# A change to a kernel

A Trainium2 kernel in Tile. Each change is traced through the code before it is run; then its result is given, and at the end why.

## The inputs

From the reference program:

~~~python
D_MODEL = 1024
BATCH = 1
SEQ = 512
DEPTH = 2
BLOCK_Q = 128
EPS = 1e-6
NEG_INF = -1e30
ROPE_THETA = 10000.0
MLA_HEADS = 8
MLA_Q_RANK = 256
MLA_KV_RANK = 128
MLA_NOPE = 64
MLA_ROPE = 32
MLA_QK = MLA_NOPE + MLA_ROPE
MLA_V = 64
SB_HEADS = 8
SB_DIM = 64
SB_WIDTH = SB_HEADS * SB_DIM
FOX_HEADS = 16
FOX_DIM = 64
FOX_WIDTH = FOX_HEADS * FOX_DIM
D_FF = ((8 * D_MODEL // 3 + 255) // 256) * 256
EVEN_IN = MLA_Q_RANK + MLA_KV_RANK + MLA_ROPE + 3 * SB_WIDTH
EVEN_OUT = MLA_HEADS * MLA_V + SB_WIDTH
ODD_IN = 3 * FOX_WIDTH + FOX_HEADS
ODD_OUT = FOX_WIDTH
DEPTH_2 = 1
N_MEM = 256
MLSTM_HEADS = 4
MLSTM_HEAD_DIM = D_MODEL // MLSTM_HEADS
MLSTM_DIM = MLSTM_HEADS * MLSTM_HEAD_DIM
MLSTM_CHUNK = 128
CONV_WIDTH = 4
SGU_GROUPS = 8
SGU_GROUP_DIM = D_MODEL // SGU_GROUPS
SGU_DIM = SGU_GROUPS * SGU_GROUP_DIM
SGU_CHUNK = 128
N_BRANCH = 2
IN_WIDTHS = (2 * MLSTM_DIM, MLSTM_DIM, MLSTM_DIM, MLSTM_HEADS, MLSTM_HEADS, SGU_DIM, SGU_DIM, N_BRANCH * D_MODEL)
def setup_inputs(seed=0):
    out = dict(first_inputs(seed))
    for name, value in second_inputs(seed + 1).items():
        if name != "x":
            out[name + "_2"] = value
    return out
def setup_inputs(seed=0):
    import zlib
    import numpy as np
    out = dict(_drawn_inputs(seed))
    spreads = {}
    factors = {'l0_mla_q_a_norm': 3.482,
     'l0_mla_q_norm': 2.677,
     'l0_mla_k_norm': 2.927,
     'norm_mix_g_2': 4.083,
     'b_gate_2': 8.0,
     'conv_b_2': 35.214,
     'mh_norm_g_2': 8.0,
     'sgu_norm_g_2': 5.923,
     'b_s_2': 5.2,
     'norm_x_g_2': 8.0,
     'norm_mem_g_2': 8.0,
     'norm_moe_g_2': 3.078,
     'b_rg_2': 29.988,
     'b_re_2': 19.912,
     'norm_f_g_2': 7.947}
    for name, (base, spread) in spreads.items():
        noise = np.random.default_rng([zlib.crc32(name.encode()), seed]).standard_normal(out[name].shape)
        drawn = base * np.exp(spread * noise) if base else spread * noise
        out[name] = __import__('jax').numpy.asarray(drawn.astype(out[name].dtype))
    for name, factor in factors.items():
        out[name] = (out[name] * factor).astype(out[name].dtype)
    return out
~~~

## The kernel

This version passes the check below. Parts that the changes do not touch are left out, as marked.

~~~python
from contextlib import ExitStack
import concourse.bass as bass
import concourse.tile as tile
from concourse import mybir
F32 = mybir.dt.float32
F32R = mybir.dt.float32r
BF = mybir.dt.bfloat16
I32 = mybir.dt.int32
U32 = mybir.dt.uint32
AF = mybir.ActivationFunctionType
ALU = mybir.AluOpType
AX = mybir.AxisListType
# ... lines 13 to 28 left out
class K:
    def __init__(self, ctx, tc, a, o):
# ... lines 31 to 34 left out
        self.rp = e(tc.tile_pool(name="rp", bufs=1))
        self.wstack = e(ExitStack())
        self.act = self.wstack.enter_context(tc.tile_pool(name="act", bufs=1))
        self.wp = self.wstack.enter_context(tc.tile_pool(name="wp", bufs=1))
        self.tstack = e(ExitStack())
        self.tmp = self.tstack.enter_context(tc.tile_pool(name="tmp", bufs=2))
        self.ps = e(tc.tile_pool(name="ps", bufs=4, space=PSUM))
        self.pt = e(tc.tile_pool(name="pt", bufs=2, space=PSUM))
# ... lines 43 to 58 left out
    def at(self):
        return self.pa.tile([128, 512], F32, name="at", tag="at")
    def mm(self):
        return self.ps.tile([128, 512], F32, name="mm", tag="mm")
    def tr(self):
        return self.pt.tile([128, 512], F32, name="tr", tag="tr")
    def wload(self, src, nk, C, raws=None):
        pieces = self.wpieces(src, nk, C, raws)
        p = next(pieces)
        for n in pieces:
            yield p
            p = n
        yield p
    def wraw(self, src, k0, nk, C, eng=None):
        n = min(max(1, 2048 // C), nk - k0)
        raw = self.rp.tile([128, 2048], F32, name="raw", tag="raw", bufs=2)
        (eng or self.nc.sync).dma_start(raw[:, : n * C].rearrange("p (k c) -> p k c", c=C), src[:, k0:k0 + n, :])
        return raw
    def wpieces(self, src, nk, C, raws=None):
# ... lines 78 to 80 left out
        for k0 in range(0, nk, kb):
            n = min(kb, nk - k0)
            raw = raws.pop(0) if raws else self.wraw(src, k0, nk, C)
            for s0 in range(0, n, max(1, kb // 2)):
                m = min(max(1, kb // 2), n - s0)
                hi = self.wp.tile([128, 1024], F32R, name="whi", tag="whi", bufs=4)
                lo = self.wp.tile([128, 1024], F32R, name="wlo", tag="wlo", bufs=4)
                rr = raw[:, s0 * C:(s0 + m) * C]
                nc.scalar.copy(hi[:, : m * C], rr)
                nc.vector.tensor_tensor(out=lo[:, : m * C], in0=rr, in1=hi[:, : m * C].bitcast(F32), op=ALU.subtract)
                h3 = hi[:, : m * C].rearrange("p (k c) -> p k c", c=C)
                l3 = lo[:, : m * C].rearrange("p (k c) -> p k c", c=C)
                for kk in range(m):
                    out.append((k0 + s0 + kk, h3[:, kk], l3[:, kk]))
                    if kk == m - 1:
                        yield out
# ... lines 97 to 99 left out
        mt(ps, ahi, bhi, start=start, stop=False)
        mt(ps, ahi, blo, start=False, stop=False)
        mt(ps, alo, bhi, start=False, stop=stop)
    def ws(self, *args, **kw):
        for _ in self.ws_steps(*args, **kw):
            pass
    def ws_steps(self, src, nk, C, hT, evac, N=512):
        nj = C // 128
        ps = [None] * nj
        for piece in self.wload(src, nk, C):
            for j in range(nj):
                if piece[0][0] == 0:
                    ps[j] = self.mm()
                for k, hi, lo in piece:
                    bh, bl = hT(k)
                    self.mm3(ps[j][:, :N], hi[:, j * 128:(j + 1) * 128], lo[:, j * 128:(j + 1) * 128], bh, bl, k == 0, k == nk - 1)
                if piece[-1][0] == nk - 1:
                    evac(j, ps[j])
                yield
    def narrow(self, src, hT, evac):
        nc = self.nc
        raw = self.rp.tile([128, 2048], F32, name="raw", tag="raw", bufs=2)[:, :256].rearrange("p (k c) -> p k c", c=32)
        both = self.wp.tile([128, 1024], F32R, name="whi", tag="whi", bufs=4)[:, :512].rearrange("p (k c) -> p k c", c=64)
        nc.sync.dma_start(raw, src)
        nc.scalar.copy(both[:, :, :32], raw)
        nc.vector.tensor_tensor(out=both[:, :, 32:], in0=raw, in1=both[:, :, :32].bitcast(F32), op=ALU.subtract)
        ps = self.mm()
        for k in range(8):
            for n in range(2):
                nc.tensor.matmul(ps[:64, :], both[:, k, :], hT(k)[n], start=k + n == 0, stop=k + n == 8)
        part = self.tmp.tile([128, D], F32, name="xn", tag="xn")[:64, :512]
        nc.scalar.copy(part, ps[:64, :])
        sel = self.tmp.tile([64, 36], F32, name="sel_n", tag="sel_n", bufs=1)
        nc.vector.tensor_reduce(out=sel[:, :32], in_=self.ident[:64, :64].rearrange("p (j f) -> p f j", f=32), op=ALU.add, axis=AX.X)
        nc.vector.tensor_copy(sel[:, 32:], sel[:, 4:8])
        ps = self.mm()
        nc.tensor.matmul(ps[:36, :], sel[:], part, start=True, stop=True)
        evac(0, ps)
    def ts(self, *args, **kw):
        for _ in self.ts_steps(*args, **kw):
            pass
    def ts_steps(self, src, nk, C, hT, evac, nt=4, first=False, last=False, whole=False, fine=False, bank=None, raws=None):
        ps = [None] * nt
        n = -(-nk // 2)
# ... lines 144 to 148 left out
        elif last and n > 2:
            sizes = [1] * (n - 3) + [3]
        pieces = self.wload(src, nk, C, raws)
        for size in sizes:
            group = [kk for _ in range(size) for kk in next(pieces)]
            for t in range(nt):
                if group[0][0] == 0:
                    ps[t] = (bank or self.mm)()
                for k, hi, lo in group:
                    ah, al = hT(k)
                    sl = slice(t * 128, (t + 1) * 128)
                    self.mm3(ps[t][:, :C], ah[:, sl], al[:, sl], hi, lo, k == 0, k == nk - 1)
                    if (whole or fine) and k % 2 and k != group[-1][0]:
                        yield
                if group[-1][0] == nk - 1:
                    evac(t, ps[t])
                yield
    def rstd(self, out, ss, n, act=False):
        nc = self.nc
        w = ss.shape[-1]
        P = ss.shape[0]
# ... lines 170 to 187 left out
    def bcast(self, src, n, name, pool=None, tag=None, eng=None, bufs=1):
        t = (pool or self.tmp).tile([128, n], F32, name=name, tag=tag or name, bufs=bufs)
        (eng or self.nc.gpsimd).dma_start(t[:], bass.AP(tensor=src.tensor, offset=src.offset, ap=[[0, 128], [1, n]]))
        return t
    def norm_tile(self, src, gb, n=D, act=True):
# ... lines 193 to 195 left out
        nc.scalar.activation(xn, src, AF.Square, accum_out=ss[:])
        rs = self.tmp.tile([128, 1], F32, name="rs", tag="rs", bufs=4)
        self.rstd(rs[:], ss[:], n, act)
        nc.vector.scalar_tensor_tensor(xn, src, rs[:], gb, op0=ALU.mult, op1=ALU.mult)
        return xn
    def split_out(self, ps, hi, lo):
        self.nc.scalar.copy(hi, ps)
        self.nc.vector.tensor_tensor(out=lo, in0=ps, in1=hi.bitcast(F32), op=ALU.subtract)
    def to_T(self, src, nk, hi, lo, t):
        nc = self.nc
        for k0 in range(0, nk, 4):
            m = min(4, nk - k0)
            pt = self.tr()
            for k in range(m):
                nc.tensor.transpose(pt[:, k * 128:(k + 1) * 128], src[:, (k0 + k) * 128:(k0 + k + 1) * 128], self.ident[:])
            p3 = pt[:, : m * 128].rearrange("p (k c) -> p k c", c=128)
            self.split_out(p3, hi[:, k0:k0 + m, t * 128:(t + 1) * 128], lo[:, k0:k0 + m, t * 128:(t + 1) * 128])
    def new_T(self, pool=None):
        hi = (pool or self.act).tile([128, 8, 512], F32R, name="hThi", tag="hThi")
        lo = (pool or self.act).tile([128, 8, 512], F32R, name="hTlo", tag="hTlo")
        return hi, lo
    def norm_T(self, gb, pinned=False, pool=None):
        hi, lo = self.new_T(pool)
        nc, xn = self.nc, {}
        if pinned:
            self.nc = Engines(nc, scalar=Pinned(self.nc.scalar, self.tc))
        with self.tc.high_priority(offset=500):
            for t in range(4):
                xn[t] = self.norm_tile(self.x[:, t, :], gb[:])
                if not pinned:
                    self.to_T(xn[t], 8, hi, lo, t)
                elif t > 0:
                    self.to_T(xn[t - 1], 8, hi, lo, t - 1)
            if pinned:
# ... lines 230 to 267 stand in the diff
                            sl = slice(t * 256, (t + 1) * 256)
                            for j in range(4):
                                js = slice(j * 128, (j + 1) * 128)
                                for k in range(8):
                                    bh, bl = hT(k)
                                    self.mm3(ps[j][:, sl], w0[k][0][:, js], w0[k][1][:, js], bh[:, sl], bl[:, sl], k == 0, k == 7)
                                if t == 1:
# ... lines 275 to 286 stand in the diff
                self.nc.vector.tensor_copy(out, src)
            else:
                self.nc.vector.tensor_scalar(out, src, scale, None, op0=ALU.mult)
        else:
            if scale is None:
                self.nc.scalar.copy(out, src)
            else:
                self.nc.scalar.mul(out, src, scale)
    def attn_steps(self, pool, pairs):
        nc = self.nc
        po = {}
        def logits(s):
            kp, q, k = pairs[s // 4][:3]
            i = s % 4
            n = (i + 1) * 128
            out = []
            for h in range(2):
                ps = self.at()
                nc.tensor.matmul(ps[:, :n], q(h)[:kp, i * 128:n], k(h)[:kp, :n], start=True, stop=False)
                nc.tensor.matmul(ps[:, i * 128:n], self.identb[:], self.mask_q[:], start=False, stop=True)
                nm = pool.tile([128, 1], F32, name="nm", tag="nm", bufs=4)
                nc.vector.tensor_reduce(out=nm[:], in_=ps[:, :n], op=ALU.max, axis=AX.X, negate=True)
                p = pool.tile([128, 512], F32, name="p", tag="p", bufs=3)
                l = pool.tile([128, 1], F32, name="l", tag="l", bufs=4)
                nc.scalar.activation(p[:, :n], ps[:, :n], AF.Exp, bias=nm[:], accum_out=l[:])
                nc.vector.reciprocal(l[:], l[:])
                nc.vector.tensor_scalar(p[:, :n], p[:, :n], l[:], None, op0=ALU.mult)
                out.append(p)
            return out
        def turn(s, ps):
            i = s % 4
            out = []
            for h, p in enumerate(ps):
                pt = self.tr()
# ... lines 321 to 324 left out
                self.copy(i + h, pT[:, :n], pt[:, :n])
                out.append(pT)
            return out
        def values(s, pTs):
            v, ohi, olo = pairs[s // 4][3:]
            i = s % 4
            if i == 0:
                po[s // 4] = self.mm()
            o = po[s // 4]
            for h, pT in enumerate(pTs):
                for b in range(i + 1):
                    nc.tensor.matmul(o[h * 64:(h + 1) * 64, i * 128:(i + 1) * 128], v(h, b), pT[:, b * 128:(b + 1) * 128], start=b == 0, stop=b == i)
            if i == 3:
                self.split_out(o[:], ohi, olo)
        n = 4 * len(pairs)
        p = logits(0)
        for s in range(n):
            yield s
            pn = logits(s + 1) if s + 1 < n else None
            yield s
            pT = turn(s, p)
            yield s
            values(s, pT)
            p = pn
    def sb_head(self, pool, q, k, v, po):
        nc = self.nc
        sps = {}
        for kb in (3, 2, 1, 0):
            n = 512 - kb * 128
            z = self.mm()
# ... lines 355 to 362 left out
            if kb < 3:
                nc.tensor.matmul(z[:, 128:256], self.nones[:], sps[kb + 1][:, :128], start=False, stop=False, skip_group_check=True)
            if kb < 2:
                late = sps[3][:, 128:256] if kb else sps[3][:, 256:]
                nc.tensor.matmul(z[:, 256:n], self.nones[:], late, start=False, stop=False, skip_group_check=True)
# ... lines 368 to 372 left out
            if n == 128:
                nc.tensor.matmul(z[:, :n], self.ntri[:], sp[:, :n], start=False, stop=True, skip_group_check=True)
            else:
# ... lines 376 to 378 left out
                nc.vector.tensor_tensor(out=spl[:, :n], in0=sp[:, :n], in1=sph[:, :n].bitcast(F32), op=ALU.subtract)
                nc.tensor.matmul(z[:, :n], self.ntri_r[:], sph[:, :n], start=False, stop=False, skip_group_check=True)
                nc.tensor.matmul(z[:, :n], self.ntri_r[:], spl[:, :n], start=False, stop=True, skip_group_check=True)
# ... lines 382 to 384 left out
            yield
        for kb in range(4):
            nc.tensor.matmul(po[:, kb * 128:], v(kb), sps[kb, "a"][:, :512 - kb * 128], start=kb == 0, stop=kb == 3)
    def sincos(self, pool, pos, keep, act):
# ... lines 389 to 392 left out
        for i, f in enumerate(INV_FREQ):
# ... lines 394 to 413 left out
    def rope(self, pool, x, t, H):
# ... lines 415 to 419 left out
        m = [pool.tile([128, H, 16], F32, name=f"rp{i}", tag=f"rp{i}", bufs=2) for i in range(4)]
# ... lines 421 to 424 left out
        g.tensor_tensor(out=r1, in0=m[0][:], in1=m[1][:], op=ALU.subtract)
        g.tensor_tensor(out=r2, in0=m[2][:], in1=m[3][:], op=ALU.add)
    def heads_T(self, src, H, w, dst, t, scale=None):
        nc = self.nc
        for h0 in range(0, H, 4):
            pt = self.tr()
            m = min(4, H - h0)
            for h in range(m):
                nc.tensor.transpose(pt[:w, h * 128:(h + 1) * 128], src[:, h0 + h, :], self.ident[:])
            self.copy(t, dst[:w, h0:h0 + m, t * 128:(t + 1) * 128], pt[:w, : m * 128].rearrange("p (h c) -> p h c", c=128), scale)
# ... lines 435 to 437 left out
    def even_(self):
        nc, a, tc = self.nc, self.a, self.tc
        ex = tc.tile_pool
# ... lines 441 to 446 left out
        for t in range(4):
# ... lines 448 to 450 left out
            if t in (1, 2):
                raws.append(self.wraw(a["w_a"], 4 * len(raws), 8, 416, sync))
# ... lines 453 to 466 left out
        with ex(name="e_act", bufs=1) as ea:
# ... lines 468 to 473 left out
            with ex(name="e_pre", bufs=1) as ep:
# ... lines 475 to 486 left out
                def ev_a(t, ps):
                    pj = ep.tile([128, 416], F32, name="pj", tag="pj", bufs=2)
                    nc.scalar.copy(pj[:], ps[:, :416])
# ... lines 490 to 495 left out
                self.ts(a["w_a"], 8, 416, hT, ev_a, first=True, raws=raws)
# ... lines 497 to 502 left out
                self.ws(a["w_sbk"], 8, 512, hT, lambda j, ps: self.copy(j, sk[:, j, :], ps[:]))
                turns = []
                for g in range(2):
                    def ev_uq(t, ps):
# ... lines 507 to 511 left out
                        nc.scalar.copy(x[:], p3)
# ... lines 513 to 517 left out
                        turns.append(lambda g=g: self.heads_T(x, 4, 96, mq[:, 4 * g:4 * g + 4], t, 96 ** -0.5))
                    uq = self.ts_steps(a["w_uq"][g], 2, 384, lambda k: (cqh[:, k], cql[:, k]), ev_uq, bank=self.at)
                    def ev_kv(t, ps):
# ... lines 521 to 525 left out
                        nc.scalar.copy(x[:, :, :64], p3)
# ... lines 527 to 533 left out
                        turns.append(lambda g=g: self.heads_T(x, 4, 96, mk[:, 4 * g:4 * g + 4], t))
                    ukv = self.ts_steps(a["w_ukv"][g], 1, 512, lambda k: (ckh[:, k], ckl[:, k]), ev_kv, bank=self.at)
                    if g == 0:
                        fill = self.ws_steps(a["w_sbq"], 8, 512, hT, ev_sq)
                    else:
                        fill = self.ts_steps(a["w_sbv"], 8, 512, hT, lambda t, ps: self.copy(t, sv[:, t, :], ps[:]))
                    for steps in (uq, ukv):
                        for _ in steps:
# ... lines 542 to 553 left out
            with ex(name="e_at", bufs=1) as ep:
                self.mark("e.attn")
                def pair(pr, o=(None, None)):
                    return (96, lambda h: mq[:, 2 * pr + h, :], lambda h: mk[:, 2 * pr + h, :],
                            lambda h, b: mv[:, b, (2 * pr + h) * 64:(2 * pr + h + 1) * 64], *o)
# ... lines 559 to 585 left out
    def odd(self):
# ... lines 587 to 589 left out
        with tc.tile_pool(name="o_act", bufs=1) as oa:
# ... lines 591 to 610 left out
            with tc.tile_pool(name="o_f", bufs=1) as of:
# ... lines 612 to 635 left out
            with tc.tile_pool(name="o_at", bufs=1) as ep:
                qk = {}
                def proj(b):
                    for n in "qk":
                        qk[n, b] = ep.tile([128, 4, 512], F32, name="f" + n, tag="f" + n, bufs=2)
                    def ev(t, ps):
# ... lines 642 to 648 left out
                        hs = slice(b * 4, b * 4 + 4)
                        nc.gpsimd.tensor_copy(x[:, 0:4, 64:65], dec[:, t, hs][:, :, None])
                        nc.gpsimd.tensor_copy(x[:, 4:8, 65:66], ndec[:, t, hs][:, :, None])
                        for i, (n, gg) in enumerate((("q", gq), ("k", gk))):
# ... lines 653 to 656 left out
                            src = pt[:66, :].rearrange("p (h c) -> p h c", c=128)
# ... lines 658 to 662 left out
                def pair(p):
                    b, o = p // 2, p % 4
                    oh, ol = (oh1, ol1) if p < 4 else (oh2, ol2)
                    return (66, lambda h: qk["q", b][:, 2 * (p % 2) + h, :], lambda h: qk["k", b][:, 2 * (p % 2) + h, :],
                            lambda h, kb: v[:, kb, (2 * p + h) * 64:(2 * p + h + 1) * 64], oh[:, o], ol[:, o])
# ... lines 668 to 682 left out
    def mixer(self):
# ... lines 684 to 689 left out
        with tc.tile_pool(name="m_act", bufs=1) as ma:
# ... lines 691 to 694 left out
            C = ma.tile([128, 4, 2, 257], F32, name="C", tag="C")
# ... lines 696 to 710 left out
            with tc.tile_pool(name="m_if", bufs=1) as mi:
# ... lines 712 to 733 left out
                def ev_if(j, ps):
# ... lines 735 to 743 left out
                    for c in range(4):
                        sl = slice(c * 128, (c + 1) * 128)
# ... lines 746 to 748 left out
                    for c in range(4):
                        sl = slice(c * 128, (c + 1) * 128)
# ... lines 751 to 939 left out
    def cross(self, n1, n2, n3):
        nc, a, tc = self.nc, self.a, self.tc
        tt = nc.vector.tensor_tensor
        with tc.tile_pool(name="x_act", bufs=1) as xa:
# ... lines 944 to 1003 left out
    def piece(self):
# ... lines 1005 to 1013 left out
        t = pool.tile([128, 2048], F32, name="raw", tag=tag, bufs=n)[:].rearrange("p (a b) -> p a b", a=2)
        p, r = self.order[self.next_piece - 1]
        src = self.a["e_w13"][p, r] if r < 8 else self.a["e_w2"][p, r - 8] if p < 15 else self.a["e_w2_last"][r - 8]
        self.nc.sync.dma_start(t.rearrange("p a b -> p (a b)"), src.rearrange("p a b -> p (a b)") if r < 8 else src.rearrange("p f h c -> p (f h c)"))
        self.pieces.append(t)
    def expert_regs(self, j):
        sl = lambda b: self.regs[0:1, b:b + 16][:, bass.ds(j, 1)]
        sp = [mybir.EngineType.SP]
        return (self.nc.values_load(sl(1), engines=sp, min_val=0, max_val=15),
                self.nc.values_load(sl(17), engines=sp, min_val=0, max_val=1))
# ... lines 1024 to 1032 left out
    def ring(self, n, name, pool=None, **kw):
        self.rings.append((n, pool or self.ctx.enter_context(self.tc.tile_pool(name=name, bufs=1, **kw)), name if pool else "ring"))
        for i in range(n):
            self.piece()
    def moe(self, out):
# ... lines 1038 to 1041 left out
        ts = nc.vector.tensor_scalar
# ... lines 1043 to 1058 left out
        slot = ma.tile([128, 4, E], F32, name="slot")
# ... lines 1060 to 1066 left out
        def gather(sel, early=()):
# ... lines 1068 to 1079 left out
            for k0 in range(0, 8, 2):
# ... lines 1081 to 1086 left out
                xe.append(xp.tile([128, 2, 256], F32, name="xe", tag="xe", bufs=4))
# ... lines 1088 to 1095 left out
        with tc.tile_pool(name="moe_r", bufs=1, side="right") as mr:
# ... lines 1097 to 1101 left out
            pair, part = T_([128, 36], "pair"), T_([128, 128], "part")
# ... lines 1103 to 1143 left out
            hs = {}
# ... lines 1145 to 1160 left out
            def first_max(v, r, m, q, j):
                shape = [128, r.stop - r.start, *q.shape[2:]]
                m, q, j = m[:, r], q[:, r], j[:, r]
                last = lambda x: x[:, :, :, None].to_broadcast(shape) if len(shape) == 4 else x.to_broadcast(shape)
# ... lines 1165 to 1218 left out
            xp = e(tc.tile_pool(name="moe_x", bufs=1, reuse_waits="tile"))
# ... lines 1220 to 1230 left out
            ex, pg, e2, dn = (jx, *(x[:, :, 0] for x in (gm, jg, v1)))
# ... lines 1232 to 1252 left out
        mp = e(tc.tile_pool(name="moe_w", bufs=1, side="right", reuse_waits="tile"))
# ... lines 1254 to 1257 left out
        def hidden(pg, pu, gs, r, n=1):
            sg = mp.tile([128, 512], F32, name="sg", tag="sgm", bufs=1)
            nc.scalar.activation(sg[:], pg[:], AF.Silu, scale=r)
            for c in range(n):
                sl = slice(c * 512 // n, (c + 1) * 512 // n)
                stt(sg[:, sl], sg[:, sl], gs, pu[:, sl], op0=ALU.mult, op1=ALU.mult)
            return sg
        def turn(sg, n=1):
            hT = mp.tile([128, 4, 128], F32, name="hT", tag="hT", bufs=1)
            flat = hT[:].rearrange("p f s -> p (f s)")
            for c in range(n):
                pt = self.mm()
                sl = slice(c * 512 // n, (c + 1) * 512 // n)
# ... lines 1271 to 1296 left out
        def quarters(y):
            sl, yh, yl = y
            return [(slice(sl.start + c, sl.start + c + 256), yh[:, c:c + 256], yl[:, c:c + 256]) for c in (0, 256)]
        def combine(sT, ys, wide=False):
            for sl, yh, yl in ys:
                for t in range(4):
# ... lines 1303 to 1307 left out
                    xs = self.x[:, t, sl]
                    tt(out=xs, in0=xs, in1=o, op=ALU.add)
                    yield t, sl
        def block_rows(j):
# ... lines 1312 to 1329 left out
            for i in range(2):
                xs = mp.tile([128, 512], F32, name="xs_j", tag=("yh", "yl")[i], bufs=1)
                ps = self.at()
                sl = slice(i * 512, (i + 1) * 512)
# ... lines 1334 to 1341 left out
                xe.append(xp.tile([128, 4, 128], F32, name="xe_j", tag="xe", bufs=4))
                tt(out=xe[i][:], in0=pt[:].rearrange("p (k s) -> p k s", s=128), in1=gc[:, k4, None].to_broadcast([128, 4, 128]), op=ALU.mult)
            return (xe,) + scatter(lambda t: sel[:, t, :], lambda t: gj[:, t, :], 2)
        def block(rows, weights):
            xe, sT, gs = rows
            pg, pu = self.mm(), self.mm()
# ... lines 1348 to 1352 left out
            sg = hidden(pg, pu, gs[:, 0:1], gs[:, 1:2])
            hT = turn(sg)
            ys = []
            for i in range(2):
                py = self.mm()
                w = weights(4 + i)[:].rearrange("p a (b c) -> p (a b) c", c=512)
                for f in range(4):
                    pe.matmul(py[:], hT[:, f, :], w[:, f], start=f == 0, stop=f == 3)
                ys.append(split_y(i, py))
            return sT, ys
        def split():
# ... lines 1364 to 1368 left out
            ts(few[:, 0], to2[:, :, 0], 32.0, 32.0, op0=ALU.is_le, op1=ALU.mult)
            stt(few[:, 0], to2[:, :, 1], 64.0, few[:, 0], op0=ALU.is_gt, op1=ALU.mult)
            nc.vector.memset(few[:, 0, :2], 0.0)
            ts(c2[:, :, 0], few[:, 0], -1.0, 64.0, op0=ALU.mult, op1=ALU.add)
            ts(c2[:, :, 1], few[:, 0], 64.0, None, op0=ALU.add)
            ts(regs[:, 33:49], few[:, 0], 1 / 32, None, op0=ALU.mult)
            ts(few[:, 1], rowi[:].to_broadcast([128, h]), 32.0, 1 / 32, op0=ALU.is_lt, op1=ALU.mult)
# ... lines 1376 to 1383 left out
            ts(w2, s2, 1.0, 64.0, op0=ALU.is_ge, op1=ALU.mult)
            ts(w[:, :, h:], s2, 64.0, -128.0, op0=ALU.is_gt, op1=ALU.mult)
            tt(out=s2, in0=s2, in1=w2, op=ALU.add)
            tt(out=s2, in0=s2, in1=w[:, :, h:], op=ALU.add)
        def further():
# ... lines 1389 to 1392 left out
            tt(out=cum, in0=tot[:], in1=cap[:], op=ALU.subtract)
            ts(nb, cum, 0.0, None, op0=ALU.is_gt)
# ... lines 1395 to 1400 left out
            ts(ej, ej, float(E - 1), 1.0, op0=ALU.min, op1=ALU.add)
            nc.vector.tensor_copy(obj[:, :, 0], ej)
            tt(out=nb, in0=cum, in1=nb, op=ALU.subtract)
# ... lines 1404 to 1407 left out
            tt(out=bj, in0=io[:, :16], in1=bj, op=ALU.subtract)
            stt(cj, bj, 128.0, cj, op0=ALU.mult, op1=ALU.add)
            ts(obj[:, :, 1], cj, -128.0, None, op0=ALU.add)
            nc.vector.tensor_copy(regs[:, 0:1], cum[:, E - 1:E])
            ts(regs[:, 1:17], ej, -1.0, None, op0=ALU.add)
            ts(regs[:, 17:33], regs[:, 1:17], 1, None, op0=ALU.bitwise_and)
            ts(regs[:, 1:17], regs[:, 1:17], 1, None, op0=ALU.logical_shift_right)
        def take():
            w = self.pieces.pop(0)
            return w
        def quad(Q):
            sel = ma.tile([128, 4, 2, 128], F32R, name="sel", tag="sel", bufs=1)
            for t in range(4):
                for p in range(2):
                    c0 = 4 * Q + 2 * p
                    ts(sel[:, t, p], io[:], slot[:, t, c0:c0 + 1], None, op0=ALU.is_equal)
                    stt(sel[:, t, p], io[:], slot[:, t, c0 + 1:c0 + 2], sel[:, t, p].bitcast(F32), op0=ALU.is_equal, op1=ALU.add)
            return sel, gather(lambda t: sel[:, t].rearrange("p a s -> p (a s)"))
        def pair(P, sel):
            sT, gs = scatter(lambda t: sel[:, t, P % 2], lambda t: gparts[:, t, P, :], 3)
            if P < 2:
                nc.vector.tensor_copy(gs[T:, 0:1], gs[T:, 1:2])
            else:
                ts(gs[:, 1:2], gs[:, 1:2], gs[:, 0:1], second[:, P:P + 1], op0=ALU.subtract, op1=ALU.mult)
                tt(out=gs[:, 0:1], in0=gs[:, 0:1], in1=gs[:, 1:2], op=ALU.add)
            return sT, gs
        def parts(P):
            if P < 2:
                return [(0, T, slice(0, 1)), (T, T, slice(1, 2))]
            x = nc.values_load(regs[0:1, 33 + P:34 + P], engines=[mybir.EngineType.PE], min_val=0, max_val=1)
            return [(0, 32, bass.ds(x, 1)), (32, 32, slice(0, 1)), (64, 32, slice(1, 2)), (96, 32, slice(1, 2))]
        last = iter(())
        def over():
            ws = [self.place() for _ in range(2)]
            n_over = nc.values_load(regs[0:1, 0:1], min_val=0, max_val=15)
            with tc.For_i(0, n_over, 1) as j:
# ... lines 1444 to 1448 left out
                for _ in self.finish(combine(sT, quarters(ys[0]) + quarters(ys[1])), 0):
                    pass
        for P in range(16):
            Q, pr = P // 2, P % 2
            if P == 15:
                norm = self.final(out, pe, fc, ones)
                next(norm)
            self.mark(f"moe{Q}.{pr}")
            runs = parts(P)
            pg, pu = self.mm(), self.mm()
            for k in range(8):
                if k == 1 or pr and k == 5:
                    for _ in range(4):
                        next(last, None)
                if not pr and k == (3 if P else 1):
                    for _ in range(3):
                        next(steps, None)
                w = take()
                for o, c in ((pg, 0), (pu, 512)):
# ... lines 1468 to 1470 left out
                if P == 15 and k in (1, 2):
                    next(norm)
                if P == 0 and k == 6:
                    cols = pair(0, sel)
            sT, gs = cols
            sg = hidden(pg, pu, gs[:, 0:1], gs[:, 2:3], 1 + P // 15)
            if pr and Q < 7:
                xe = next(steps)
            if not pr:
                for _ in last:
                    pass
            hT = turn(sg, 1 + P // 15)
            if not pr:
                cols = pair(P + 1, sel)
            if P == 15:
                self.table("natural_log_exp_and_others")
            if pr and Q < 7:
                next(steps)
                cols = pair(P + 1, sel)
# ... lines 1490 to 1494 left out
            for q in range(4):
                if P < 15:
                    if q % 2 == 0:
                        py = self.mm()
# ... lines 1499 to 1503 left out
                    if q % 2:
                        ys.append(split_y(q // 2, py))
                else:
                    py = self.mm()
# ... lines 1508 to 1512 left out
                    self.split_out(py[:, :256], *y)
                    for _ in done:
                        pass
                    done = self.finish(combine(sT, [(slice(q * 256, q * 256 + 256), *y)], True), q)
            for _ in done:
                pass
            last = combine(sT, ys[::-1], True) if P < 15 else iter(())
# ... lines 1520 to 1523 left out
    def place(self):
        n, pool, tag = self.rings[0]
        return pool.tile([128, 2, D], F32, name="ring", tag=tag, bufs=n)
    def final(self, out, pe, gain, ones):
        nc, mp = self.nc, self.mp
        self.o_ss = mp.tile([128, 4, 4], F32, name="fss")
        self.tmp = mp
# ... lines 1531 to 1534 left out
        gb = self.place()
# ... lines 1536 to 1538 left out
        yield
        for i in range(2):
            ps, sl = self.at(), slice(i * 512, (i + 1) * 512)
            pe.matmul(ps[:], ones[:], diag[:, sl], start=True, stop=True)
            self.copy(i, self.o_gb[:, sl], ps[:])
            yield
    def finish(self, steps, i):
        nc, ss = self.nc, self.o_ss
        tt = nc.vector.tensor_tensor
        for n, (t, sl) in enumerate(steps):
            i += n in (4, 8, 12)
            xs, scr = self.x[:, t, sl], self.o_scr[:, t * 256:(t + 1) * 256]
            if i == 3 and t > 1:
                nc.vector.scalar_tensor_tensor(scr, xs, 1.0, xs, op0=ALU.mult, op1=ALU.mult, accum_out=ss[:, i, t:t + 1])
            else:
                nc.scalar.activation(scr, xs, AF.Square, accum_out=ss[:, i, t:t + 1])
            if i < 3:
                nc.gpsimd.tensor_tensor(out=self.o_rows[t][:, sl], in0=xs, in1=self.o_gb[:, sl], op=ALU.mult)
# ... lines 1557 to 1560 left out
            if i == 3 and t % 2:
                r = slice(t - 1, t + 1)
# ... lines 1563 to 1575 left out
            yield
    def out_proj(self, w, hi, lo, done=(0, 0), between=None):
        self.mark("out_proj")
        for half in range(2):
            if half and between:
                between()
            for _ in self.out_steps(w, hi, lo, half, done[half], 8 - done[half], last=half == 1):
                pass
    def out_steps(self, w, hi, lo, half, k0, n, **kw):
        def ev(t, ps):
            xs = self.x[:, t, half * 512:(half + 1) * 512]
            self.nc.vector.tensor_tensor(out=xs, in0=xs, in1=ps[:], op=ALU.add)
        return self.ts_steps(w[half][:, k0:k0 + n], n, 512, lambda k: (hi[k0 + k], lo[k0 + k]), ev, **kw)
TWO_PI = 6.283185307179586
PI_LO = 3.1415925
ROUND = 12582912.0
CW = [6.28125, 0.0019350051879882812, 3.0199159819e-07]
INV_FREQ = [1.0, 0.5623413324356079, 0.3162277638912201, 0.17782793939113617, 0.10000000149011612, 0.05623413249850273,
            0.03162277489900589, 0.017782794311642647, 0.009999999776482582, 0.005623413249850273, 0.003162277629598975,
            0.0017782794311642647, 0.0010000000474974513, 0.000562341301701963, 0.0003162277571391314, 0.00017782794020604342]
def pack(i):
    import numpy as np
    w = {}
    def blk(m, c):
        k, f = m.shape
        return np.ascontiguousarray(m.reshape(k // 128, 128, f // c, c).transpose(2, 1, 0, 3))
    win = i["l0_w_in"]
    w["w_a"] = blk(win[:, :416], 416)[0]
    w["w_sbq"] = blk(win[:, 416:928], 512)[0]
    w["w_sbk"] = blk(win[:, 928:1440], 512)[0]
    w["w_sbv"] = blk(win[:, 1440:], 512)[0]
    w["w_uq"] = blk(i["l0_mla_w_q_up"], 384)
    u = i["l0_mla_w_kv_up"].reshape(128, 2, 4, 2, 64).transpose(0, 1, 3, 2, 4).reshape(128, 1024)
    w["w_ukv"] = blk(u, 512)
    for l in ("l0", "l1"):
# ... lines 1611 to 1617 stand in the diff
    w["m_w_qk"] = blk(win[:, :2048], 512)
    w["m_w_v"] = blk(win[:, 2048:3072], 512)
    w["m_w_o"] = blk(win[:, 3072:4096], 512)
    w["m_w_if"] = blk(np.pad(win[:, 4096:4104], ((0, 0), (0, 24))), 32)[0]
    w["m_w_u"] = blk(win[:, 4104:5128], 512)
    w["m_w_sv"] = blk(win[:, 5128:6152], 512)
    w["m_w_g"] = blk(win[:, 6152:], 512)
    w["m_w_out"] = blk(i["w_out_2"][0], 512)
    w["m_conv_w"] = np.ascontiguousarray(i["conv_w_2"][0].reshape(4, 16, 128).transpose(2, 1, 0))
    w["m_conv_b"] = np.ascontiguousarray(i["conv_b_2"][0].reshape(16, 128).T)
    w["m_w_sT"] = np.ascontiguousarray(i["w_s_2"][0].transpose(2, 0, 1))
    w["m_b_sT"] = np.ascontiguousarray(i["b_s_2"][0].T)
    w["m_b_if"] = np.ascontiguousarray(i["b_if_2"])
    w["m_b_gate"] = np.ascontiguousarray(i["b_gate_2"])
    w["m_norm_mix"] = np.ascontiguousarray(i["norm_mix_g_2"])
    w["m_mh_norm"] = np.ascontiguousarray(i["mh_norm_g_2"])
    w["m_sgu_norm"] = np.ascontiguousarray(i["sgu_norm_g_2"])
    w["x_w_q"] = blk(i["w_xq_2"][0], 512)
    w["x_w_k"] = blk(i["w_xkv_2"][0][:, :1024], 512)
    w["x_w_v"] = blk(i["w_xkv_2"][0][:, 1024:], 512)
    w["x_w_o"] = blk(i["w_xo_2"][0], 512)
    w["x_mem"] = np.ascontiguousarray(i["mem_2"])
    w["x_norm_x"] = np.ascontiguousarray(i["norm_x_g_2"])
    w["x_norm_mem"] = np.ascontiguousarray(i["norm_mem_g_2"])
    w["e_norm_c"] = np.ascontiguousarray(i["norm_moe_g_2"].reshape(8, 128).T)
    w["norm_f_c"] = np.ascontiguousarray(i["norm_f_g_2"].reshape(8, 128).T)
    w["e_b"] = np.concatenate([i["b_rg_2"][0], i["b_re_2"][0]])
    w["e_w_r"] = blk(np.concatenate([i["w_rg_2"][0], i["w_re_2"][0]], 1), 36)[0]
    w13 = np.stack([i["w1_2"][0], i["w3_2"][0]], 2).reshape(16, 2, 8, 128, 1024)
    w["e_w13"] = np.ascontiguousarray(w13.transpose(0, 2, 3, 1, 4))
    w2 = i["w2_2"][0].reshape(16, 2, 2, 2, 128, 2, 512)
    w["e_w2"] = np.ascontiguousarray(w2.transpose(0, 5, 2, 4, 3, 1, 6)).reshape(16, 4, 128, 2, 2, 512)
    w["e_w2_last"] = np.ascontiguousarray(i["w2_2"][0][30:].reshape(2, 4, 128, 4, 256).transpose(3, 2, 1, 0, 4))
    win = i["l1_w_in"]
    w["w_fqk"] = blk(np.stack([win[:, :1024].reshape(1024, 4, 256), win[:, 1024:2048].reshape(1024, 4, 256)], 2).reshape(1024, 2048), 512)
    w["w_fv"] = blk(win[:, 2048:3072], 512)
    w["w_f"] = blk(np.pad(win[:, 3072:], ((0, 0), (0, 16))), 32)[0]
    for n in ("l1_fox_f_bias", "l1_fox_q_norm", "l1_fox_k_norm", "x", "positions", "l0_attn_norm", "l0_mla_q_a_norm", "l0_mla_kv_a_norm", "l0_mla_q_norm", "l0_mla_k_norm", "l0_ffn_norm", "l1_attn_norm", "l1_ffn_norm"):
        w[n] = np.ascontiguousarray(i[n])
    return w
def build(ctx, tc, a, out):
    k = K(ctx, tc, a, out)
    k.even()
    k.ffn(a["l0_ffn_norm"], a["l0_w_gu"], a["l0_w_dn"], own=True)
# ... lines 1662 to 1666 left out
def kernel(**inputs):
    import numpy as np
    import concourse.bacc as bacc
    from concourse.bass_utils import run_bass_kernel_spmd
    arrays = pack({n: np.asarray(v) for n, v in inputs.items()})
# ... lines 1672 to 1678 left out
~~~

## The check

Each version is built for the chip and then run in the instruction-level simulator with its race detector on. The run must end, and the outputs must be finite and agree with the reference within bounds. A version can fail by a data race, a semaphore race, a deadlock, NaN or inf, wrong values, a read of memory that it has not written, or a refusal by the build. The simulator fills memory that was never written with NaN and refuses most reads of bytes that still belong to an earlier tile. Tile gives a tile its slot at its first write; tiles of one tag take their slots in the order in which the code first writes them, while other ready work may be reordered; a deadlock over slots is found when the kernel is built. The race detector takes semaphore waits and drains, with what follows from them, as order. Queue order serves between TensorE's matmuls and transposes, except in the row-tile case below; on another engine it does not order a compute instruction's write after an earlier compute instruction's read, whatever the distance. It also counts as data races, when nothing orders them, two engines on one PSUM bank and 32-partition quadrant, reads included; two matmuls from different row tiles of one tiling mode into one bank and quadrant; and two Pool instructions in which different Q7 cores both read or both write the same 16 partitions, the cores being counted from each operand's start partition. A wait on an engine's compute instruction covers its earlier compute instructions. Most reads of SBUF or PSUM bytes last written under another tensor's name are refused, padding included.

## Change 1, to the kernel above

~~~diff
--- before.py
+++ after.py
@@ -230,38 +230,94 @@
                 self.to_T(xn[3], 8, hi, lo, 3)
         self.nc = nc
         return lambda k: (hi[:, k], lo[:, k])
+    SEVEN = ((2, (0,), 0, True, False, 0, 0, 1),
+             (4, (0, 1), 1, True, False, 1, 2, 1),
+             (5, (0, 1, 3), 0, False, False, 1, 0, -1),
+             (6, (3,), 1, False, True, 1, 0, 1),
+             (3, (1, 3), 0, False, False, 1, 2, -1),
+             (0, (2,), 2, True, True, 0, 0, 1),
+             (1, (0, 1, 2, 3), 0, False, True, 0, 2, 1))
+    def forms_of(self, src, b0, b1, ring):
+        nc = self.nc
+        def load(blocks, p0, m):
+            w = ring.pop(0)
+            ring.append(w)
+            w = w[:, : m * 512].rearrange("p (k c) -> p k c", c=512)
+            for i, b in enumerate(blocks):
+                s = src[b][:, p0:p0 + m]
+                if i:
+                    nc.gpsimd.dma_start(w, s, accum_op=ALU.add)
+                else:
+                    nc.sync.dma_start(w, s)
+            return w
+        todo = [(f[1], p0, min(2, b1 - p0)) for f in self.SEVEN for p0 in range(b0, b1, 2)]
+        ahead = [load(*todo.pop(0)) for _ in range(len(ring) - 1)]
+        yield
+        while ahead:
+            if todo:
+                ahead.append(load(*todo.pop(0)))
+            yield ahead.pop(0)
+    def seven(self, forms, weights):
+        nc = self.nc
+        n = len(forms)
+        chains = [[bank(), bank()] for bank in (self.mm, self.at, self.tr)]
+        for form, _, c, start, stop, half, tokens, sign in self.SEVEN:
+            ps = chains[c]
+            for p0 in range(0, n, 2):
+                m = min(2, n - p0)
+                src = next(weights)
+                hi = self.wp.tile([128, 1024], F32R, name="whi", tag="whi", bufs=4)
+                lo = self.wp.tile([128, 1024], F32R, name="wlo", tag="wlo", bufs=4)
+                h3, l3 = (w[:, : m * 512].rearrange("p (k c) -> p k c", c=512) for w in (hi, lo))
+                nc.scalar.copy(h3, src)
+                nc.vector.tensor_tensor(out=l3, in0=src, in1=h3.bitcast(F32), op=ALU.subtract)
+                for t in range(2):
+                    sl = slice(t * 128, (t + 1) * 128)
+                    for k in range(m):
+                        ah, al = (f[:, form, sl] for f in forms[p0 + k])
+                        for i, (x, y) in enumerate(((ah, h3), (ah, l3), (al, h3))):
+                            nc.tensor.matmul(ps[t][:], x, y[:, k], start=start and p0 + k + i == 0, stop=stop and p0 + k == n - 1 and i == 2, skip_group_check=True)
+                    if p0 + m == n:
+                        xs = self.x[:, tokens + t, half * 512:(half + 1) * 512]
+                        nc.vector.tensor_tensor(out=xs, in0=xs, in1=ps[t][:], op=ALU.add if sign > 0 else ALU.subtract)
     def ffn(self, g, wgu, wdn, own=False):
         nc = self.nc
         gb = self.bcast(g, D, "gb")
         with self.tc.tile_pool(name="ff", bufs=1) as fp:
             def pair():
-                return (fp.tile([128, 512], F32R, name="fhi", tag="fhi", bufs=13),
-                        fp.tile([128, 512], F32R, name="flo", tag="flo", bufs=13))
+                return [fp.tile([128, 7, 256], F32R, name=n, tag=n, bufs=4) for n in ("fhi", "flo")]
             w0 = []
-            for k0 in (0, 4):
-                raw = self.rp.tile([128, 2048], F32, name="raw", tag="raw", bufs=2)
-                nc.sync.dma_start(raw[:].rearrange("p (k c) -> p k c", c=512), wgu[0][:, k0:k0 + 4, :])
-                for k in range(4):
-                    hi, lo = pair()
-                    self.split_out(raw[:, k * 512:(k + 1) * 512], hi[:], lo[:])
-                    w0.append((hi, lo))
+            for k in range(8):
+                if k % 4 == 0:
+                    raw = self.rp.tile([128, 2048], F32, name="raw", tag="raw", bufs=2)
+                    nc.sync.dma_start(raw[:].rearrange("p (k c) -> p k c", c=512), wgu[0][:, k:k + 4, :])
+                if k % 3 == 0:
+                    both = [w[:].rearrange("p f c -> p (f c)") for w in pair()]
+                w0.append([w[:, k % 3 * 512:k % 3 * 512 + 512] for w in both])
+                self.split_out(raw[:, k % 4 * 512:k % 4 * 512 + 512], *w0[-1])
             hT = self.norm_T(gb, pool=fp if own else None)
-            for (b0, b1) in ((0, 6), (6, 11)):
-                hs = []
+            ring = [(self.act if own else fp).tile([128, 8, 512], F32, name="ring" + n, tag=n)[:, i:i + 2].rearrange("p k c -> p (k c)")
+                    for n in ("hThi", "hTlo") for i in range(0, 8, 2)]
+            for (b0, b1) in ((0, 4), (4, 8), (8, 11)):
+                forms = []
+                weights = self.forms_of(wdn, b0, b1, ring)
                 for b in range(b0, b1):
-                    pg = {}
+                    q = fp.tile([128, 7, 256], F32, name="q", tag="q", bufs=1)
                     def evac(j, ps):
+                        o = q[:, 2:4] if j % 2 == 0 else q[:, 0:2]
+                        o = o.rearrange("p f c -> p (f c)")
                         if j < 2:
-                            sg = fp.tile([128, 512], F32, name="sg", tag="sg", bufs=3)
-                            nc.scalar.activation(sg[:], ps[:], AF.Silu)
-                            pg[j] = sg
+                            nc.scalar.activation(o, ps[:], AF.Silu)
                             return
-                        sg = pg[j - 2]
+                        nc.vector.tensor_tensor(out=o, in0=o, in1=ps[:], op=ALU.mult)
+                        if j == 2:
+                            return
                         hi, lo = pair()
-                        nc.vector.tensor_tensor(out=sg[:], in0=sg[:], in1=ps[:], op=ALU.mult)
-                        nc.scalar.copy(hi[:], sg[:])
-                        nc.vector.tensor_tensor(out=lo[:], in0=sg[:], in1=hi[:].bitcast(F32), op=ALU.subtract)
-                        hs.append((hi, lo))
+                        for o, x, y, op in ((4, 3, 1, ALU.subtract), (5, 4, 2, ALU.subtract), (3, 2, 3, ALU.subtract), (6, 0, 5, ALU.add)):
+                            nc.vector.tensor_tensor(out=q[:, o], in0=q[:, x], in1=q[:, y], op=op)
+                        for o in (slice(0, 3), slice(3, 7)):
+                            self.split_out(q[:, o], hi[:, o], lo[:, o])
+                        forms.append((hi, lo))
                     if b == 0:
                         ps = [self.mm() for _ in range(4)]
                         for t in range(2):
@@ -275,12 +331,9 @@
                                     evac(j, ps[j])
                     else:
                         self.ws(wgu[b], 8, 512, hT, evac)
-                nk = 2 * (b1 - b0)
-                for half in range(2):
-                    def evac2(t, ps):
-                        xs = self.x[:, t, half * 512:(half + 1) * 512]
-                        nc.vector.tensor_tensor(out=xs, in0=xs, in1=ps[:], op=ALU.add)
-                    self.ts(wdn[half][:, 2 * b0:2 * b1, :], nk, 512, lambda k: (hs[k][0][:], hs[k][1][:]), evac2, last=b0 > 0 and half == 1)
+                    if b == b0:
+                        next(weights)
+                self.seven(forms, weights)
     def copy(self, i, out, src, scale=None):
         if i % 2:
             if scale is None:
@@ -1611,7 +1664,7 @@
         g, u = i[l + "_w_gate"], i[l + "_w_up"]
         gu = np.stack([g.reshape(1024, 11, 256), u.reshape(1024, 11, 256)], 2).reshape(1024, 11 * 512)
         w[l + "_w_gu"] = blk(gu, 512)
-        w[l + "_w_dn"] = blk(i[l + "_w_down"], 512)
+        w[l + "_w_dn"] = np.ascontiguousarray(i[l + "_w_down"].reshape(11, 2, 128, 2, 512).transpose(1, 3, 2, 0, 4)).reshape(4, 128, 11, 512)
         o = i[l + "_w_o"] if l == "l1" else i[l + "_w_o"].reshape(2, 4, 128, 1024).transpose(1, 0, 2, 3).reshape(1024, 1024)
         w[l + "_w_o"] = blk(o, 512)
     win = i["w_in_2"][0]
~~~

### Trace

1. The hunks, in order.
 - `SEVEN` is a table of form, weight blocks, chain, start, stop, half, tokens and sign.
 - `forms_of` loads sums of `src[b]` into `ring` entries. The first block goes by `nc.sync.dma_start`, later ones by `nc.gpsimd.dma_start(..., accum_op=ALU.add)`.
 - `seven` takes two banks each from `mm`, `at` and `tr`, splits weights into `whi`/`wlo` (4 slots each), and adds chains to `self.x`.
 - `ffn`: `fhi`/`flo` become `[128, 7, 256]` with 4 slots, and `w0` is packed three to a tile. `ring` is made under tags `hThi`/`hTlo`, the blocks run in groups 4, 4, 3, and `q` (1 slot) replaces `sg`.
 - The tail calls `next(weights)` after the first block and `self.seven` after the group.
 - `pack`: `w_dn` becomes `(4, 128, 11, 512)`.

2. Layout of the weights. `reshape(11, 2, 128, 2, 512).transpose(1, 3, 2, 0, 4)` gives (f half, column half, row, block, column). Index 0 is B11, 1 is B12, 2 is B21 and 3 is B22. `src[b][:, p0:p0 + m]` is `[128, m, 512]`, which matches `w`.

3. Layout of the activations. `o = q[:, 2:4] if j % 2 == 0 else q[:, 0:2]` puts f half 0 in q2 (tokens 0-255, A11) and q3 (A21), and f half 1 in q0 (A12) and q1 (A22). At j = 3 the forms are:
 - q4 = A21 - A22
 - q5 = q4 - A11
 - q3 = A11 - A21
 - q6 = A12 + q5
 The order matters because q3 is overwritten, and q4 reads it first. That closes.

4. Is the algebra right? Chain 0 starts as A11·B11, which goes to C11; form 0 adds A12·B21, so C11 is right.
 - C12 = -(A11·B11 + q5(B11+B12+B22)) + q4(B11+B12) + q6·B22. This reduces to A11·B12 + A12·B22.
 - C22 = q4(B11+B12) - (chain 0 after form 3) = A21·B12 + A22·B22.
 - C21 = the whole of chain 0 = A21·B11 + A22·B21.
 No wrong-value fault here.

5. Does the accumulation survive the reads between forms? Only `p0 + k + i == 0` with `start` clears bits, once per bank per group: forms 2, 4 and 0. Each chain's two token tiles are separate banks. The Trainium skill allows a synchronised read of a partial sum in the middle of a group, and Tile orders VectorE's read of `ps[t]` against the next matmul. This closes.

6. Legality of the accumulating load. It is issued from GpSimd, with float32 on both sides and SBUF as destination. The Trainium skill ties accumulation during DMA to that software path, so the engine is legal. The same-byte adds need waits between them, which Tile's write tracking supplies on overlapping access.

7. `w0` slots: k = 0, 3, 6 take three pairs, each using at most 1536 of 1792 columns. Block 0's forms take the fourth slot, and blocks 1 to 3 reuse the `w0` slots once block 0's matmuls are done. The next group's pairs follow `seven` in code. No cycle there.

8. Space: `fhi`/`flo` 57344 bytes plus `q` 7168 is 64512, against 26 × 2048 + 6144 = 59392 before, so growth is 5120. With `own` false, `fp` also gains 32768 for the ring, reaching the size the `own` case has with its `hT`. The constants' pools are left out, so the total cannot be formed.

9. How many tiles does `ring` hold? The line is `ring = [(self.act if own else fp).tile([128, 8, 512], F32, name="ring" + n, tag=n)[:, i:i + 2]... for n in ("hThi", "hTlo") for i in range(0, 8, 2)]`. The `.tile(...)` call is the element expression, so it is evaluated for every (n, i). There are eight calls, four per tag. Each entry slices a different tile, rather than two tiles being cut into four pieces each.
 Call the `hThi` tiles R0 to R3 and the `hTlo` tiles R4 to R7. Both pools have `bufs=1`, and the call gives no other count. All of R0 to R3 therefore need one slot.

10. The first group by hand: b0 = 0, b1 = 4, so `todo` has 7 × 2 = 14 loads. `ring.pop(0)` then `ring.append(w)` rotates: loads 0 to 7 go to R0 to R7, load 8 goes to R0 again, load 9 to R1, up to load 13 in R5. Seven loads are called ahead, load 7 comes before piece 0 is yielded, and load 8 before piece 1.

11. Does R0 give up its slot before load 1? A tile's release depends on all its accessors. R0's include load 8 and the `nc.scalar.copy(h3, src)` and subtract of piece 8, and further uses in later groups. Load 1 is R1's first write, so it needs the `hThi` slot and must wait for those.

12. Can piece 8 be consumed without piece 1? Its copy first writes the ninth `whi` tile of `seven`. Tiles of tag `whi` are first written in code order, so piece 1's `whi` tile must be written before it. That write reads R1, filled by load 1.
 The circle is:
 - load 1 waits for R0's release;
 - the release waits for piece 8's copy;
 - that copy waits for piece 1's copy by tag order;
 - piece 1's copy waits for load 1.
 No reordering opens it, since each edge is a data, slot or tag-order edge.

13. Does `own` change this? The first `ffn` has `own=True`, so the tags are in `self.act`, also one slot each; with `own` false they are in `fp`, likewise. `hTlo` has the same shape: R4 is used again at load 12, after R5's load 5. Both calls are stuck.

14. Weighing: the arithmetic, PSUM flags and operands close. The space total is open, with a modest growth. The ring's eight tiles over two single slots form a cycle certain on every schedule, in the first group of the first `ffn`. The forecast is a deadlock over slots, found when the kernel is built.

Verdict before the run: it deadlocks (chance of passing: 4 in 100).

### Result

The version deadlocked.

~~~text
DeadlockException: Deadlock detected!
Tile sel_n_11241 (needed by I-11242, InstTensorReduce from kernel.py::133) is waiting for a slot of tag 'sel_n' (without tag= or offset=, a tile's tag is its name) of pool 'tmp' (bufs=1); all of that tag's slots are held by sel_n_5787.
Tile ringhThi_3149 (needed by I-3368, InstDMACopy from kernel.py::251) is waiting for a slot of tag 'hThi' of pool 'act' (bufs=1); all of that tag's slots are held by ringhThi_3148.
Tile ringhTlo_3153 (needed by I-3376, InstDMACopy from kernel.py::251) is waiting for a slot of tag 'hTlo' of pool 'act' (bufs=1); all of that tag's slots are held by ringhTlo_3152.
Tile gb_8317 (needed by I-8318, InstDMACopy from kernel.py::190) is waiting for a slot of tag 'gb' (without tag= or offset=, a tile's tag is its name) of pool 'tmp' (bufs=1); all of that tag's slots are held by gb_5493.
Tile raw_4193 (needed by I-4194, InstDMACopy from kernel.py::75) is waiting for a slot of tag 'raw' (without tag= or offset=, a tile's tag is its name) of pool 'rp' (bufs=2); all of that tag's slots are held by raw_4045, raw_4083.
If the tiles on a line above must be live at the same time, raise bufs= for their tag or give some of them another tag.
  line 1728, in kernel: with tile.TileContext(nc) as tc, ExitStack() as ctx:
~~~

## Trying a fix

Steps 9 to 12 found this fault. The message's `ringhThi_3149` is R1 waiting on R0, `ringhThi_3148`, and `ringhTlo_3153` is R5 waiting on R4, `ringhTlo_3152`, both in pool `act` with bufs=1. The repair allocates one tile per tag and cuts it into four pieces.

~~~diff
--- before.py
+++ after.py
@@ -297,6 +297,6 @@
                 self.split_out(raw[:, k % 4 * 512:k % 4 * 512 + 512], *w0[-1])
             hT = self.norm_T(gb, pool=fp if own else None)
-            ring = [(self.act if own else fp).tile([128, 8, 512], F32, name="ring" + n, tag=n)[:, i:i + 2].rearrange("p k c -> p (k c)")
-                    for n in ("hThi", "hTlo") for i in range(0, 8, 2)]
+            whole = [(self.act if own else fp).tile([128, 8, 512], F32, name="ring" + n, tag=n) for n in ("hThi", "hTlo")]
+            ring = [w[:, i:i + 2].rearrange("p k c -> p (k c)") for w in whole for i in range(0, 8, 2)]
             for (b0, b1) in ((0, 4), (4, 8), (8, 11)):
                 forms = []
~~~

Two tiles now fill the two slots, and the eight entries are disjoint ranges of them, so load 1 needs no new slot. Load 8 waits for piece 0's readers, which precede it in code. Slot sizes do not change, but the space total remains open. The accumulating loads and the partial-sum reads in `seven` have not yet passed the check and could hide a second fault. The printed arithmetic closes, so a pass is more likely than not. Chance of passing: 75 in 100.

The patched version passed the check.

The run confirms the allocation fix and, for this build, that the space suffices; the accumulating loads and partial-sum reads of `seven` passed the same check. The patched version was not run on a chip. The patch cures the fault for the check: one tile per tag, cut into four disjoint pieces, as the rotation assumes. It gives up no part of the change, and no other printed place shows the slip.

## Why change 1 failed

One slot holds one live tile, and a tile reused by a rotation keeps its slot until its last accessor is done. The rule comes from `bufs=1` in the code, the release rule and the message. Before the change `ffn` had no ring: `new_T` made one tile per tag in each call, and `wraw` made a new `raw` tile for each load, with two slots and no return to an earlier tile.

On a chip. The build stops while the instructions are being ordered, so no program exists and nothing reaches a chip.

The trace in hindsight. The forecast was right. Step 9 decided it: the `.tile(...)` call is evaluated eight times. Steps 10 to 12 then close the circle, with 14 loads, load 8 back in the first tile and `whi` tag order.

The recount agrees: 57344 + 7168 = 64512 against 59392, a growth of 5120. Step 8 rested on left-out pools, and the patched version settles that the space suffices. It keeps `SEVEN`, `forms_of`, `seven` and the new `pack` line unchanged, so what steps 2 to 7 examined passes in the simulator. For step 13's `own` false half, the message shows nothing of its own: for the ring's tiles it names only pool `act`.

To carry over. When a change builds a ring of buffer pieces in a comprehension, count how often `.tile(...)` is evaluated per tag against `bufs`. If there are more tiles than slots and the ring comes round to the first tile again, check whether that tile's release waits for work behind a later tile.
